# A change to a kernel

A Trainium2 kernel in raw Bass. Each change is traced through the code before it is run; then its result is given, and at the end why.

## The inputs

From the reference program:

~~~python
D_MODEL = 1024
BATCH = 1
SEQ = 256
DEPTH = 2
N_CONV_LAYERS = DEPTH // 2
N_MLA_LAYERS = DEPTH - N_CONV_LAYERS
CONV_WIDTH = 3
V_HEAD_DIM = 128
N_HEADS = D_MODEL // V_HEAD_DIM
QK_NOPE_DIM = 128
QK_ROPE_DIM = 64
KV_LORA_RANK = D_MODEL // 4
Q_LORA_RANK = 3 * D_MODEL // 8
D_FF = -(-8 * D_MODEL // (3 * 256)) * 256
ROPE_THETA = 10000.0
RMS_EPS = 1e-6
Q_BLOCK = 128
DEPTH_2 = 1
EPS = 1e-6
GRID_W = 64
D_MIX = D_MODEL
GLA_HEADS = 4
GLA_DK = 64
GLA_DV = 128
GLA_KEY_WIDTH = GLA_HEADS * GLA_DK
GLA_WIDTH = GLA_HEADS * GLA_DV
GLA_GATE_RANK = 16
GLA_GATE_NORM = 16.0
GLA_CHUNK = 64
ATT_HEADS = 8
ATT_KV_HEADS = 2
ATT_HEAD_DIM = 64
ATT_WIDTH = ATT_HEADS * ATT_HEAD_DIM
ATT_KV_WIDTH = ATT_KV_HEADS * ATT_HEAD_DIM
N_GROUPS = 8
EXPERTS_PER_GROUP = 8
N_EXPERTS = N_GROUPS * EXPERTS_PER_GROUP
TOP_K = 2
D_EXPERT = 512
MOE_BLOCK = 128
D_IN = 2336
_drawn_inputs = setup_inputs
def setup_inputs(seed=0):
    out = dict(first_inputs(seed))
    for name, value in second_inputs(seed + 1).items():
        if name != "x":
            out[name + "_2"] = value
    return out
def setup_inputs(seed=0):
    import zlib
    import numpy as np
    out = dict(_drawn_inputs(seed))
    spreads = {}
    factors = {'conv_ffn_norm_g': 3.571,
     'kv_norm_g': 6.471,
     'kv_latent_norm_g': 5.748,
     'mla_norm_g': 8.0,
     'mla_q_norm_g': 8.0,
     'mla_ffn_norm_g': 3.34,
     'gla_up_fwd_bias_2': 3.766,
     'gla_up_bwd_bias_2': 4.036,
     'gla_out_gain_2': 4.461,
     'q_norm_gain_2': 3.543,
     'k_norm_gain_2': 4.444,
     'att_out_gain_2': 4.831,
     'norm2_gain_2': 2.947,
     'b_group_2': 8.0,
     'b_expert_2': 7.219,
     'final_gain_2': 2.826}
    for name, (base, spread) in spreads.items():
        noise = np.random.default_rng([zlib.crc32(name.encode()), seed]).standard_normal(out[name].shape)
        drawn = base * np.exp(spread * noise) if base else spread * noise
        out[name] = __import__('jax').numpy.asarray(drawn.astype(out[name].dtype))
    for name, factor in factors.items():
        out[name] = (out[name] * factor).astype(out[name].dtype)
    return out
~~~

## The kernel

This version passes the check below. Parts that the changes do not touch are left out, as marked.

~~~python
import concourse.bass as bass
from concourse import mybir
import numpy as np
F32 = mybir.dt.float32
F32R = mybir.dt.float32r
I32 = mybir.dt.int32
U32 = mybir.dt.uint32
ALU = mybir.AluOpType
ACT = mybir.ActivationFunctionType
AX = mybir.AxisListType.X
P = 128
T = 256
TT = T // P
D = 1024
KD = D // P
EPS = 1e-6
# ... lines 17 to 19 left out
HEADS = 8
NOPE = 128
ROPE = 64
VD = 128
QR = 384
# ... lines 25 to 27 left out
AH, AKV, AD = 8, 2, 64
NG, EPG = 8, 8
NE = NG * EPG
DE = 512
CAP = 32
QUAD = P // CAP
BIG_NEG = -3.0e38
# ... lines 35 to 48 left out
U_WIN = U_FFN2 + N_FFN
N_WIN = 10
U_WOUT = U_WIN + N_WIN
U_MOE = U_WOUT + 4
# ... lines 53 to 70 left out
def shape_constants():
    c = np.zeros((P, NCONST), np.float32)
    def put(name, a):
        at, n = CONST[name]
# ... lines 75 to 87 left out
    for tt in range(TT):
        t = tt * P + p
        row, col = (t // 64).astype(np.float32), (t % 64).astype(np.float32)
        ang = np.concatenate([row[:, None] * inv, col[:, None] * inv], axis=1).astype(np.float32)
        at = CONST["ax_cos"][0] + 32 * tt
        c[:, at:at + 32] = np.cos(ang)
        at = CONST["ax_sin"][0] + 32 * tt
# ... lines 95 to 99 left out
def program(nc, a, consts_d, out):
    sems, chained = {}, {}
    def s(name):
        name = chained.get(name, name)
        if name not in sems:
            sems[name] = nc.alloc_semaphore(name)
        return sems[name]
    stages = {}
    for kind, runs in (
            ("acc", [(t, 2) for t in ("cv", "ffn1", "mla", "ffn2", "mix")]),
# ... lines 110 to 120 stand in the diff
                    ("mo", 2)]),
            ("h", [("cv", 3), ("ffn1", 3), ("mla", 3), ("ffn2", 3), ("mix", 3)])):
        base = 0
        for tag, n in runs:
            stages[f"{tag}_{kind}"] = (f"all_{kind}", base)
            base += n
    for sem, runs in (
            ("win_pe", [("logits", 1), ("aqT", 1), ("akT", 1), ("gscores", 1), ("kl_T", 1), ("kv", 1), ("own", 1), ("past", 1)]),
# ... lines 129 to 134 left out
    def mark(name, n):
        sem, base = stages.get(name, (name, 0))
        return s(sem), base + n
# ... lines 138 to 156 left out
    at = nc.lookup_mloc(x_slots).addr
# ... lines 158 to 161 left out
    small = sb("small", [P, 256])
    WORK = 14336
    work = sb("work", [P, WORK])
    ps = nc.alloc_psum_tensor("ps", [P, 8, 512], F32)
# ... lines 166 to 168 left out
    def const(name):
        at, n = CONST[name]
        return cst[:, at:at + n]
    ident = const("ident")
    def col(name, i=0):
        return pcol[:, ROWS[name] + i:ROWS[name] + i + 1]
    def wk(at, n):
        assert at + n <= WORK
        return work[:, at:at + n]
    def bank(b, n=512, at=0):
        return ps[:, b, at:at + n]
    def num(u, i=None):
        return u if i is None else i * RAW + u
    def load(sp, u, unit, i=None):
        src, n = unit
        if u >= RAW:
            sp.wait_ge(s("raw_read"), num(u - RAW + 1, i))
        sp.dma_start(raw[:, u % RAW, 0:n], src).then_inc(s(f"raw_full{u % RAW}"), 16)
    def load_pair(sp, q, unit):
        if q < 2:
            sp.wait_ge(s("raw_read"), U_WIN + (6, 8)[q])
        else:
            sp.wait_ge(s("used"), U_WIN + 6 + q)
        sp.dma_start(ring[:, pair_at(q) + 1, :], unit[0]).then_inc(s(f"raw_full{(U_WOUT + q) % RAW}"), 16)
    def pair_hi(act, q):
        u = U_WOUT + q
        act.wait_ge(s(f"raw_full{u % RAW}"), 16 * (u // RAW + 1))
        act.activation(w_pair[:, pair_at(q), :], ring[:, pair_at(q) + 1, :], ACT.Copy).then_inc(s("hi_done"), 1)
    def pair_lo(dve, q):
        dve.wait_ge(s("hi_done"), U_WOUT + q + 1)
        dve.tensor_tensor(w_pair[:, pair_at(q) + 1, :], ring[:, pair_at(q) + 1, :], w_pair[:, pair_at(q), :].bitcast(F32), ALU.subtract)\
            .then_inc(s("raw_read"), 1)
    def split_hi(act, u, n, i=None):
        rev = u // RAW + 1
        act.wait_ge(s(f"raw_full{u % RAW}"), 16 * rev if i is None else i * 16 + 16 * rev)
        if u >= SPLIT:
            act.wait_ge(s("used"), num(u - SPLIT + 1, i))
        act.activation(w_split[:, u % SPLIT, 0, 0:n], raw[:, u % RAW, 0:n], ACT.Copy).then_inc(s("hi_done"), 1)
    def split_lo(dve, u, n, i=None):
        dve.wait_ge(s("hi_done"), num(u + 1, i))
        dve.tensor_tensor(w_split[:, u % SPLIT, 1, 0:n], raw[:, u % RAW, 0:n],
                          w_split[:, u % SPLIT, 0, 0:n].bitcast(F32), ALU.subtract).then_inc(s("raw_read"), 1)
    def lo_half(dve, u, half):
        n = size[u] // 2
        at = slice(n * half, n * half + n)
        dve.wait_ge(s("hi_done"), u + 1)
        return dve.tensor_tensor(w_split[:, u % SPLIT, 1, at], raw[:, u % RAW, at], w_split[:, u % SPLIT, 0, at].bitcast(F32), ALU.subtract)
    def first_hi(act):
        half = UNIT // 2
        act.wait_ge(s("first_half"), 16)
        act.activation(w_split[:, 0, 0, 0:half], raw[:, 0, 0:half], ACT.Copy).then_inc(s("first_hi"), 1)
        act.wait_ge(s("raw_full0"), 16)
        act.activation(w_split[:, 0, 0, half:UNIT], raw[:, 0, half:UNIT], ACT.Copy).then_inc(s("hi_done"), 1)
    def first_lo(dve):
        half = UNIT // 2
# ... lines 224 to 241 left out
    def keep_busy(pe, n, b):
        for _ in range(n):
            pe.matmul(bank(b), zeros[:, :], zeros[:, None, :].broadcast_to([P, 4, P]), start=True, stop=True, skip_group_check=True)
    def by_channel(pe, u, out_bank, x, i=None, ready=None, halves=False):
# ... lines 246 to 258 left out
        last.then_inc(s("used"), 1)
# ... lines 260 to 262 left out
        for tt in tiles:
# ... lines 264 to 281 left out
        for tt in range(TT):
# ... lines 283 to 315 left out
    sel = sb("sel", [P, TT, P])
# ... lines 317 to 321 left out
    def dve_step(dve, ins):
        steps["dve"] += 1
        ins.then_inc(s("dve_steps"), 1)
        dve.wait_ge(s("dve_steps"), steps["dve"])
    XN = 0
    SQ = (2048, 8448)
    def square(act, tag, q, tt):
        name, value = mark(f"{tag}_ssq", q)
        if value:
            act.wait_ge(name, value)
        x = h[:, tt, :]
        act.activation(wk(SQ[tag == "n2"], D), x, ACT.Square, accum_out=small[:, tt:tt + 1]).then_inc(s("all_ssq"), 1)
    def norm_act(act, tag, after):
        for tt in range(TT):
            act.wait_ge(*after(tt))
            square(act, tag, tt, tt)
    def tile_rstd_pool(pool, tag, q, tt):
        pool.wait_ge(*mark(f"{tag}_mean", q + 1))
        pool.tensor_tensor(small[:, 4 + tt:5 + tt], small[:, 2 + tt:3 + tt], const("half")[:, 0:1], ALU.pow).then_inc(s("all_rstd"), 1)
    def norm_pool(pool, tag):
        for tt in range(TT):
            tile_rstd_pool(pool, tag, tt, tt)
    def tile_rstd_dve(dve, tag, q, tt):
        dve.wait_ge(*mark(f"{tag}_ssq", q + 1))
        dve.tensor_scalar(small[:, 2 + tt:3 + tt], small[:, tt:tt + 1], 1.0 / D, EPS, ALU.mult, ALU.add).then_inc(s("all_mean"), 1)
# ... lines 347 to 350 left out
        for tt in range(TT):
            tile_rstd_dve(dve, tag, tt, tt)
            normed_rows(dve, tt)
    def norm_pe(pe, tag):
        for tt in range(TT):
            pe.wait_ge(*mark(f"{tag}_xn", tt + 1))
            for k in range(KD):
                last = pe.transpose(bank(k // 2, P, (k % 2) * T + tt * P), wk(XN + tt * D + k * P, P), ident)
                if tt == TT - 1 and k % 2:
                    last.then_inc(s("all_T"), 1)
    def turn_rows(pe, prev, tag, tt, ks):
# ... lines 362 to 368 stand in the diff
    def other_rows(pe, prev, tag):
        for ks in (range(4), range(4, KD)):
            turn_rows(pe, prev, tag, 1, ks)
    def squares_act(act, prev, tag, tt):
        act.wait_ge(*mark(f"{prev}_h", (1, 3)[tt]))
        square(act, tag, tt, tt)
    def add_sums(dve, units_done, prev, split=None):
        for q in range(3):
            if split is not None and q % 2 == 0:
                last = lo_half(dve, split, q // 2)
                if q:
                    last.then_inc(s("raw_read"), 1)
            tt, at, n = ((0, 0, D), (1, 0, 512), (1, 512, 512))[q]
            if q < 2:
                dve.wait_ge(*mark(f"{prev}_acc", q + 1))
            else:
                dve.wait_ge(s("used"), units_done)
            src = ps[:, 4 + 2 * tt + at // 512:4 + 2 * tt + (at + n) // 512, :].rearrange("p b n -> p (b n)")
            dve.tensor_tensor(h[:, tt, at:at + n], h[:, tt, at:at + n], src, ALU.add).then_inc(s("all_h"), 1)
    def both_rstd_dve(dve, tag):
        dve.wait_ge(*mark(f"{tag}_ssq", 2))
        dve.tensor_scalar(small[:, 2:4], small[:, 0:2], 1.0 / D, EPS, ALU.mult, ALU.add).then_inc(s("all_mean"), 1)
        dve.wait_ge(*mark(f"{tag}_rstd", 1))
    def both_rstd_pool(pool, tag, at=4):
        pool.wait_ge(*mark(f"{tag}_mean", 1))
        pool.tensor_tensor(small[:, at:at + 2], small[:, 2:4], const("half")[:, 0:1].broadcast_to([P, 2]), ALU.pow).then_inc(s("all_rstd"), 1)
# ... lines 395 to 397 left out
        for tt in range(TT):
# ... lines 399 to 402 left out
        for tt in range(TT):
# ... lines 404 to 476 left out
    def conv_out(pe, j, u):
        pe.wait_ge(s("cv_alo"), j + 1)
        last = by_token(pe, u, ACC, (aT_hi[:, j % 2], aT_lo[:, j % 2]), [0, 1], 2, D, 512, False, j == JC - 1,
                        between=first_rows(pe, "cv", "ffn1") if j == JC - 1 else None)
        last.then_inc(s("used"), 1)
    def conv_act(act):
# ... lines 483 to 488 left out
        for j in range(JC):
            u = conv_first_unit(j)
            def a_hi():
                act.wait_ge(s("cv_y"), 2 * j + 2)
                if j >= 2:
                    act.wait_ge(s("used"), conv_out_unit(j - 2) + 1)
                act.activation(aT_hi[:, j % 2].rearrange("p f t -> p (f t)"), wk(CV + 2048, 512), ACT.Copy)\
                    .then_inc(s("cv_ahi"), 1)
            act.wait_ge(s("used"), u + 1)
            if j:
                act.wait_ge(s("cv_z"), j)
            act.activation(wk(CV, 512), bank(conv_bank(j, 0)), ACT.Copy).then_inc(s("cv_c"), 1)
# ... lines 501 to 513 left out
    def conv_dve(dve):
# ... lines 515 to 523 left out
        for j in range(JC):
# ... lines 525 to 528 left out
            def each(op):
                for f in range(2):
                    last = op(f)
                dve_step(dve, last)
# ... lines 533 to 539 left out
            dve.wait_ge(s("used"), u + 2)
# ... lines 541 to 548 left out
            dve.wait_ge(s("used"), u + 3)
# ... lines 550 to 554 left out
            if j == ROWS_AT:
# ... lines 556 to 559 left out
                dve.tensor_tensor(gain, gain, pcol[:, ROWS["final_norm"]:ROWS["final_norm"] + KD], ALU.mult).then_inc(s("norm1_gain"), 1)
# ... lines 561 to 570 left out
    def ffn_pe(pe, n, base):
        t = f"ffn{n}"
        prev, after = (("cv", "mla"), ("mla", "n1"))[n - 1]
# ... lines 574 to 582 left out
        def down(u, slot_j, jj, i=None, last_block=False):
# ... lines 584 to 586 left out
            last.then_inc(s("used"), 1)
# ... lines 588 to 593 left out
    def ffn_act(act, n, base, prev, gain):
# ... lines 595 to 602 left out
        def a_hi(slot_j, jj, used, i=None):
            act.wait_ge(s(f"{t}_a"), jj)
            if used is not None:
                act.wait_ge(s("used"), num(used, i))
# ... lines 607 to 620 left out
    def ffn_dve(dve, n, base, gain, prev):
# ... lines 622 to 631 left out
        def gate(u, parity, jj0, i=None):
            dve.wait_ge(s("used"), num(u + 1, i))
# ... lines 634 to 636 left out
        def gated(u, parity, jj, jj0, i=None):
            dve.wait_ge(s("used"), num(u + 2, i))
# ... lines 639 to 663 left out
    def rstd_dve(dve, tag, groups, at, n):
# ... lines 665 to 667 left out
        last.then_inc(s("all_mean"), 1)
# ... lines 669 to 688 left out
        for tt in range(TT):
# ... lines 690 to 695 left out
        for c, src in ((c1, ang), (c2, r), (c3, r)):
# ... lines 697 to 806 left out
        def out_unit(q, tiles=range(TT)):
            pe.wait_ge(s("at_lo"), 2 * q + 2)
            last = by_token(pe, u + 10 + q, ACC, xT, [2 * q, 2 * q + 1], 2, D, 512, q == 0, q == 3,
                            between=first_rows(pe, "mla", "ffn2") if q == 3 else None, tiles=tiles)
# ... lines 811 to 820 left out
        for tt in range(TT):
# ... lines 822 to 829 left out
        for half in range(2):
# ... lines 831 to 912 left out
        for half in range(2):
# ... lines 914 to 941 left out
        for tt in range(TT):
# ... lines 943 to 950 left out
        for tt in range(TT):
# ... lines 952 to 956 left out
        for tt in range(TT):
# ... lines 958 to 1027 left out
        dve.tensor_scalar(small[:, 2:4], small[:, 0:2], 1.0 / D, EPS, ALU.mult, ALU.add).then_inc(s("all_mean"), 1)
        for tt in range(TT):
# ... lines 1030 to 1034 left out
        dve.tensor_scalar(small[:, 22:24], small[:, 20:22], 1.0 / D, EPS, ALU.mult, ALU.add).then_inc(s("all_mean"), 1)
        for tt in range(TT):
# ... lines 1037 to 1045 left out
        for tt in range(TT):
# ... lines 1047 to 1051 left out
        pool.tensor_tensor(small[:, 24:26], small[:, 22:24], const("half")[:, 0:1].broadcast_to([P, 2]), ALU.pow).then_inc(s("all_rstd"), 1)
# ... lines 1053 to 1101 left out
        for tt in range(TT):
# ... lines 1103 to 1146 left out
        for tt in range(TT):
# ... lines 1148 to 1167 left out
        for tt in range(TT):
# ... lines 1169 to 1181 left out
        for tt in range(TT):
# ... lines 1183 to 1197 left out
        act_step(act, act.activation(blk(5), blk(3), ACT.Exp, scale=-1.0))
# ... lines 1199 to 1202 left out
        for tt in range(TT):
# ... lines 1204 to 1212 left out
        act.activation(blk(6), blk(2), ACT.Exp, scale=-1.0).then_inc(s("e"), 1)
# ... lines 1214 to 1217 left out
        for tt in range(TT):
# ... lines 1219 to 1225 left out
        for at, first, n in parts:
# ... lines 1227 to 1229 left out
        for at, first, n in parts:
# ... lines 1231 to 1233 left out
        dve.tensor_scalar(small[:, 170:190], small[:, 88:108], 1.0 / AD, EPS, ALU.mult, ALU.add).then_inc(s("all_mean"), 1)
# ... lines 1235 to 1256 left out
        for tt in range(TT):
# ... lines 1258 to 1262 left out
        for tt in range(TT):
# ... lines 1264 to 1266 left out
    def qk_scaled_pool(pool):
        pool.wait_ge(*mark("qkn_rstd", 1))
        groups = wk(QK, 1280).rearrange("p (g c) -> p g c", c=AD)
        pool.tensor_tensor(groups, groups, small[:, 190:210][:, :, None].broadcast_to([P, 20, AD]), ALU.mult).then_inc(s("qk"), 1)
    def win_dve(dve):
# ... lines 1272 to 1278 left out
        dve.wait_ge(s("rb"), rb_turns["n1"])
        dve.wait_ge(s("used"), u + 4)
        dve.tensor_tensor(work[0:16, ZT:ZT + 512].rearrange("p (z t) -> p z t", z=2), ps[0:16, 6, :].rearrange("p (z t) -> p z t", z=2),
                          rb[0:16, None, :].broadcast_to([16, 2, T]), ALU.mult).then_inc(s("zt"), 1)
# ... lines 1283 to 1288 left out
        dve.wait_ge(s("used"), u + 6)
# ... lines 1290 to 1294 left out
            dve.tensor_tensor_scan(chunks(5, 0)[:, g, :], const("ones")[:, 0:CH], chunks(2, 0)[:, g, :], 0.0, ALU.mult, ALU.add)
            last = dve.tensor_tensor_scan(chunks(4, 1)[:, g, :], const("ones")[:, 0:CH], chunks(2, 1)[:, g, :], 0.0, ALU.mult, ALU.add)
# ... lines 1297 to 1333 left out
    def gla_masked_dve(dve):
        dve.wait_ge(s("mask_room"), 1)
        dve.wait_ge(*mark("gscores", 1))
        for d in range(2):
            for half in range(2):
# ... lines 1339 to 1341 left out
                for par in range(2):
                    dst = work[rows, A[(3, 7)[d]]:A[(3, 7)[d]] + 1024].rearrange("p (g c) -> p g c", c=2 * P)[:, :, par * P + 64 * half:par * P + 64 * half + 64]
                    src = ps[rows, 6 + par, 256 * d:256 * d + 256].rearrange("p (g c) -> p g c", c=64)
# ... lines 1345 to 1369 left out
        for tt in range(TT):
# ... lines 1371 to 1381 left out
    def gqa_pe(pe):
# ... lines 1383 to 1389 left out
        def turned(v):
            if v:
                pe.wait_ge(s("apt_read"), v)
            for kk in range(TT):
                for tt in range(TT):
                    last = pe.transpose(bank(P_BANK, P, T * kk + P * tt), xw(PB2 + 512 * (v % 2) + T * tt + P * kk, P), ident)
            last.then_inc(s("aprobs_T"), 1)
# ... lines 1397 to 1405 left out
        def w_out(q):
            by_token(pe, U_WOUT + q, ACC, oT, [2 * q, 2 * q + 1], 2, D, 512, q == 0, q == 3,
                     between=first_rows(pe, "mix", "n2") if q == 3 else None).then_inc(s("used"), 1)
# ... lines 1409 to 1435 left out
        first_w_out(0).then_inc(s("used"), 1)
# ... lines 1437 to 1447 left out
    def gla_rstd_pool(pool):
        for tt in range(TT):
            pool.wait_ge(*mark("g_mean", tt + 1))
            pool.tensor_tensor(small[:, 80 + 4 * tt:84 + 4 * tt], small[:, 72 + 4 * tt:76 + 4 * tt],
                               const("half")[:, 0:1].broadcast_to([P, 4]), ALU.pow).then_inc(s("all_rstd"), 1)
    def gqa_act(act):
        for t in range(AH + 1):
            if t < AH:
# ... lines 1456 to 1459 left out
                for tt in range(TT):
                    last = act.activation(xw(PB2 + 512 * (t % 2) + T * tt, T), bank(t % 2, T, T * tt), ACT.Exp,
                                          bias=small[:, m + tt:m + tt + 1], scale=AD ** -0.5,
                                          accum_out=small[:, m + 2 + tt:m + 3 + tt])
                last.then_inc(s("aexps"), 1)
            if t == 4:
                act.wait_ge(*mark("past", 1))
                act.activation(blk(0), ps[:, 6:8, :].rearrange("p b n -> p (b n)"), ACT.Copy).then_inc(s("past_read"), 1)
            if t >= 1:
# ... lines 1469 to 1472 left out
                act.activation(xw(PT2 + 512 * (v % 2), 512), bank(P_BANK), ACT.Copy).then_inc(s("apt_read"), 1)
            if t == 1:
                act.wait_ge(*mark("kl_T", 1))
                act.activation(blk(6), ps[:, 4:6, :].rearrange("p b n -> p (b n)"), ACT.Copy).then_inc(s("klt"), 1)
            if t == 4:
                for tt in range(TT):
# ... lines 1479 to 1481 left out
                    last.then_inc(s("all_ssq"), 1)
# ... lines 1483 to 1486 left out
        for tt in range(TT):
            last = act.activation(wk(A[2] + 512 * tt, 512), xw(OA + 512 * tt, 512), ACT.Square, accum_out=small[:, 164 + tt:165 + tt])
        last.then_inc(s("all_ssq"), 1)
        pair_hi(act, 2)
        operand_act(act, "mo", "on_T", [(ON_BANK, 2), (ON_BANK + 1, 2)], lambda k: col("att_out", k), oT, first=4)
    def gqa_dve(dve):
# ... lines 1493 to 1502 left out
        def gla_mean(tt):
            dve.wait_ge(*mark("g_ssq", tt + 1))
            dve.tensor_scalar(small[:, 72 + 4 * tt:76 + 4 * tt], small[:, 64 + 4 * tt:68 + 4 * tt], 1.0 / DV, EPS, ALU.mult, ALU.add)\
                .then_inc(s("all_mean"), 1)
# ... lines 1507 to 1535 left out
        for tt in range(TT):
# ... lines 1537 to 1539 left out
        operand_dve(dve, "mo", [(ON_BANK, 2), (ON_BANK + 1, 2)], lambda k: col("att_out", k), oT, first=4)
    XT2, XSTAT = 5120, 4096
    LG, EL, EM = 7168, 7328, 7456
    ONE = 7584
    AA, GATE, RANK, TMP = 7840, 7968, 8096, 8240
    TSEL = 7168
    GU, SI, AT, YS, ST = 8448, 8704, 8832, 9088, 9600
    N2 = 248
# ... lines 1548 to 1643 stand in the diff
        dve.wait_ge(s("gsum"), 2)
        dve.wait_ge(s("vexp"), 2)
        dve_step(dve, dve.tensor_scalar(by_tile(32), by_tile(31), 1.0, None, ALU.add))
        dve.reciprocal(by_tile(33), by_tile(32))
        dve_step(dve, dve.reciprocal(by_tile(34), by_tile(9)))
        dve_step(dve, dve.tensor_tensor(by_tile(36), by_tile(33), by_tile(34), ALU.mult))
        dve_step(dve, dve.tensor_tensor(by_tile(37), by_tile(36), by_tile(31), ALU.mult))
        for tt in range(TT):
            last = dve.tensor_scalar(wk(GATE + NE * tt, NE), wk(ONE + 128 * tt, NE), by_tile(36)[:, tt, :], None, ALU.mult)
        dve_step(dve, last)
        for tt in range(TT):
# ... lines 1655 to 1661 stand in the diff
            last = dve.tensor_scalar(small[:, 131 + q:132 + q], small[:, 130:131], float(CAP * (q + 1)), None, ALU.is_gt)
        dve_step(dve, last)
        dve_step(dve, dve.tensor_reduce(small[:, 140:141], small[:, 131:131 + more], AX, ALU.add))
        dve_step(dve, dve.tensor_scalar(small[:, 141:142], small[:, 140:141], 1.0, None, ALU.add))
        dve.tensor_copy(rounds_i[:, :], small[:, 141:142]).then_inc(s("rounds"), 1)
    T_BANK, X_BANK = 2, 3
    def round_count(eng):
        return eng.value_load(rounds_i[0:1, 0:1], min_val=1, max_val=T // CAP)
# ... lines 1670 to 1711 left out
        at = RAW + 2 * ((U_WOUT + 1 + k - 6) % SPLIT)
# ... lines 1713 to 1715 left out
        at = (wk(XT2, D), wk(XT2 + D, D), frow[:, :], late_consts[:, :])[k]
# ... lines 1717 to 1728 left out
    def moe_sp(sp):
        def first_free(k):
            if k == 0:
                sp.wait_ge(s("raw_read"), U_WOUT)
            elif k == 2:
                sp.wait_ge(*mark("osum", 2))
            elif k in (3, 7):
                sp.wait_ge(s("used"), U_WOUT)
            elif k == 4:
                sp.wait_ge(*mark("on_T", 2))
            else:
                sp.wait_ge(s("used"), U_WOUT + 1 + (1, 5, 8, 6).index(k) if k < 9 else U_MOE)
        def whole(d, at):
            sp.dma_start(slot_of(d), a["moe_units"][bass.ds(at, 1)].rearrange("a p (u n) -> p (a u) n", u=2)).then_inc(landed(d), 16)
        def apart(r):
# ... lines 1744 to 1754 stand in the diff
        def refill(r, d):
            sp.wait_ge(s("moe_read"), r * DOUBLES + last_in(d) + 1)
            whole(d, d)
        def one_round(r):
            if not isinstance(r, int):
# ... lines 1760 to 1775 left out
            sp.dma_start(frow[:, :], a["final_gain_2"][None, :].broadcast_to([P, D])).then_inc(s("rows_loaded"), 16)
# ... lines 1777 to 1788 left out
    def moe_pe(pe):
# ... lines 1790 to 1793 left out
        def up_like(at, d, b, lane, half):
# ... lines 1795 to 1800 left out
            for k in range(4):
                for j in range(QUAD):
                    last = pe.matmul(ps[CAP * j:CAP * j + CAP, b, 0:BLK], xstat[:, 4 * half + k, CAP * lane:CAP * lane + CAP],
                                     w[k][:, j // 2, BLK * (j % 2):BLK * (j % 2) + BLK], start=half == k == 0, stop=half == 1 and k == 3,
                                     skip_group_check=True)
            last.then_inc(s("moe_read"), 1)
        def down_part(w, ks, b, par):
            for k in ks:
                for j in range(QUAD):
                    last = pe.matmul(ps[CAP * j:CAP * j + CAP, b, 0:BLK], astat[par][:, k % 2, k // 2, :], w[:, k, BLK * j:BLK * j + BLK],
                                     start=k == 0, stop=k == 3, skip_group_check=True)
# ... lines 1812 to 1815 left out
        def gather(quad, half, b):
            if half == 0:
                pe.wait_ge(s("sel"), quad + 1)
            for k in range(4 * half, 4 * half + 4):
                for tt in range(TT):
# ... lines 1821 to 1826 stand in the diff
            for c in range(2):
                pe.transpose(bank(b, P, P * c), wk(GU + P * c, P), ident)
            for tt in range(TT):
                last = pe.transpose(bank(b, P, 2 * P + P * tt), wk(TSEL + 256 * par + P * tt, P), ident)
            last.then_inc(s("gu_T"), 1)
        def combine(par, final=False):
            for tt in range(TT):
                for j in range(QUAD):
                    rows = slice(CAP * j, CAP * j + CAP)
                    at = ST + 256 * par + P * tt
                    last = pe.matmul(bank(4 + j, BLK, BLK * tt), work[rows, at:at + P], work[rows, YS + BLK * par:YS + BLK * par + BLK],
                                     start=False, stop=True, skip_group_check=True)
            if final:
                last.then_inc(s("combined"), 1)
        def step(e, E, quad, q, more, at):
            d, par, lane = 3 * q - 1, q % 2, q % QUAD
            if lane == 0:
                pe.wait_ge(s("xa"), quad + 1)
# ... lines 1845 to 1849 left out
            if lane == 0:
                pe.wait_ge(s("xd"), quad + 1)
            up_like(at, d + 1, par, lane, 1)
            if more and lane >= 2:
                if lane == 3:
                    pe.wait_ge(s("xa"), quad + 2)
                gather(quad + 1, lane - 2, X_BANK)
            pe.wait_ge(s("a_mul"), E)
# ... lines 1858 to 1869 stand in the diff
            n = None
            if isinstance(r, int):
                pe.wait_ge(s("rounds"), 1)
                n = round_count(pe)
            one_step(step, r, NE - 2, False)
            at, q = (r, LOOPS), NE - 1 - LOOPS * LOOP
            d = 3 * q - 1
            up_like(at, d, 1, QUAD - 1, 0)
# ... lines 1878 to 1880 left out
            up_like(at, d + 1, 1, QUAD - 1, 1)
# ... lines 1882 to 1895 left out
    def moe_act(act):
        act.activation(small[:, 250:251], cst[:, 0:1], ACT.Silu)
        act.sem_inc(s("y_out"), 1)
        def x_half(quad):
            act.wait_ge(s("x_first"), quad + 1)
# ... lines 1901 to 1903 left out
        def gu_out(at, d, par):
            act.wait_ge(s("moe_read"), doubles_before(at, d + 2))
            act.activation(wk(GU, BLK), bank(par, BLK), ACT.Copy).then_inc(s("gu_read"), 1)
        def turned(E, par, b):
            act.wait_ge(s("gu_T"), E + 1)
            act.activation(wk(ST + 256 * par, 256), bank(b, 256, 256), ACT.Copy)
            act.activation(wk(SI, 128).rearrange("p (c j m) -> p c j m", c=2, j=2),
                           bank(b, 256).rearrange("p (c s j m) -> p c s j m", c=2, s=2, j=2)[:, :, 0, :, :], ACT.Silu).then_inc(s("si"), 1)
        def y_out(at, d, par, b):
            act.wait_ge(s("moe_read"), doubles_before(at, d + 1))
            act.activation(wk(YS + BLK * par, BLK), bank(b, BLK), ACT.Copy).then_inc(s("y_out"), 1)
# ... lines 1915 to 1940 left out
        def last_out(done):
            act.wait_ge(s("moe_read"), done * DOUBLES)
            act.activation(wk(YS + BLK, BLK), bank(0, BLK), ACT.Copy).then_inc(s("y_out"), 1)
# ... lines 1944 to 1950 left out
    def moe_dve(dve):
        gain2 = pcol[:, ROWS["norm2"] + 4:ROWS["norm2"] + 8]
        def column(at, e, tt, n=1):
# ... lines 1954 to 1956 left out
        def select(e, quad):
            for tt in range(TT):
                chosen = dve.tensor_tensor(sel[:, tt, :].rearrange("p (j m) -> p j m", j=QUAD),
                                           const("iota")[:, None, 1:CAP + 1].broadcast_to([P, QUAD, CAP]),
                                           column(RANK, e, tt, QUAD)[:, :, None].broadcast_to([P, QUAD, CAP]), ALU.is_equal)
            chosen.then_inc(s("chosen"), 1)
            dve.wait_ge(s("chosen"), quad + 1)
            for tt in range(TT):
                last = dve.tensor_scalar(sel[:, tt, :], sel[:, tt, :], small[:, N2 + tt:N2 + tt + 1], None, ALU.mult)
            last.then_inc(s("sel"), 1)
# ... lines 1967 to 1972 left out
        def x_half(quad, b):
            dve.wait_ge(s("x_second"), quad + 1)
            dve.tensor_tensor(xstat[:, 4:8, :], bank(b).rearrange("p (k m) -> p k m", k=4),
                              gain2[:, :, None].broadcast_to([P, 4, P]), ALU.mult).then_inc(s("xd"), 1)
# ... lines 1977 to 1980 left out
        def step(e, E, quad, q, more, at):
            par, lane = q % 2, q % QUAD
            if more and lane == 2:
                select(e + 2, quad + 1)
            a_mul(E - 1, 1 - par, T_BANK)
            places(e, par)
            if more and lane == 3:
# ... lines 1988 to 1994 stand in the diff
            places(0, 0)
            for e in range(1, FIRST_STEP):
                one_step(step, r, e, True)
            expert_loop(dve, r, step)
            n = None
            if isinstance(r, int):
# ... lines 2001 to 2006 left out
            dve.tensor_scalar(wk(RANK, 2 * NE), wk(RANK, 2 * NE), -float(CAP), None, ALU.add).then_inc(s("next_ranks"), 1)
# ... lines 2008 to 2015 left out
    def end_act(act, n):
        act.wait_ge(s("combined"), n + 1)
        for tt in range(TT):
            for part in range(2):
                if (tt, part) != (0, 0):
                    act.wait_ge(s("gained_out"), 1 if tt == 0 else 2)
                act.activation(part_of(wk(SQ[0] + D * tt, D), part), part_sums(tt, part), ACT.Square, scale=1.0 / 32,
                               accum_out=small[:, 2 * part + tt:2 * part + tt + 1]).then_inc(s("all_ssq"), 1)
        act.wait_ge(*mark("end_rstd", TT))
        act.activation(h[:, 1, HALF:D], h[:, 1, HALF:D], ACT.Copy, scale=small[:, 7:8]).then_inc(s("result_act"), 1)
        act.wait_ge(s("result_act"), 1)
        act.dma_start(out[0, P:T, HALF:D], h[:, 1, HALF:D]).then_inc(s("stored"), 16)
    def end_pool(pool):
        for tt in range(TT):
            pool.wait_ge(*mark("end_mean", tt + 1))
            pool.tensor_tensor(small[:, 6 + tt:7 + tt], small[:, 4 + tt:5 + tt], const("half")[:, 0:1], ALU.pow).then_inc(s("all_rstd"), 1)
    def end_dve(dve, n):
        def gained(part):
            dve.tensor_tensor(part_of(h[:, 1, :], part), part_sums(1, part), part_of(frow[:, :], part), ALU.mult).then_inc(s("gained_out"), 1)
        def mean(tt):
            dve.wait_ge(*mark("end_ssq", 2 * tt + 2))
            dve.scalar_tensor_tensor(small[:, 4 + tt:5 + tt], small[:, tt:tt + 1], EPS, small[:, 2 + tt:3 + tt], ALU.add, ALU.add)                .then_inc(s("all_mean"), 1)
# ... lines 2038 to 2057 left out
    rowp = sb("rowp", [P, 2 * AD + NG + NE])
    pos_i = sb("pos_i", [P, TT], I32)
    top_i = sb("top_i", [P, 32], U32)
# ... lines 2061 to 2063 left out
    with nc.Block() as block:
# ... lines 2065 to 2107 left out
        def _(pool):
# ... lines 2109 to 2117 left out
            pool.dma_start(wr[:, :, 0:NG], rows_by_chunk(a["w_group_2"][0])).then_inc(s("params"), 16)
            pool.dma_start(wr[:, :, NG:NG + NE], rows_by_chunk(a["w_expert_2"][0])).then_inc(s("params"), 16)
            for at, n, src in ((0, AD, "q_norm_gain_2"), (AD, AD, "k_norm_gain_2"), (2 * AD, NG, "b_group_2"),
                               (2 * AD + NG, NE, "b_expert_2")):
                pool.dma_start(rowp[:, at:at + n], a[src].broadcast_to([P, n])).then_inc(s("rowp"), 16)
            for t in ("ffn1", "mla"):
                both_rstd_pool(pool, t)
            rstd_pool(pool, "latq", 12, 2)
            rstd_pool(pool, "latkv", 16, 2)
            both_rstd_pool(pool, "ffn2")
            pool.wait_ge(*mark("mla_h", 3))
            pool.dma_start(wk(GROW, D), a["final_norm_g"][None, :].broadcast_to([P, D])).then_inc(s("grow"), 16)
            rope_tabs_pool(pool)
            end1_pool(pool)
            qk_rope_pool(pool)
            rstd_pool(pool, "qkn", 170, 20)
            qk_scaled_pool(pool)
# ... lines 2135 to 2141 stand in the diff
            act.dma_start(cst[:, 0:N_EYE], consts_d[:, 0:N_EYE]).then_inc(s("ident_loaded"), 16)
            load_rows(act, FIRST_ROWS)
            conv_act(act)
            ffn_act(act, 1, U_FFN1, "cv", lambda k: col("ffn1_norm", k))
            mla_act(act)
            ffn_act(act, 2, U_FFN2, "mla", lambda k: col("ffn2_norm", k))
# ... lines 2148 to 2180 left out
def packed_weights(v):
# ... lines 2182 to 2193 left out
    plain, turned = heads[:, :, 0:NOPE].reshape(QR, HEADS * NOPE), heads[:, :, NOPE:].reshape(QR, HEADS * ROPE)
# ... lines 2195 to 2236 left out
~~~

## The check

Each version is built for the chip and then run in the instruction-level simulator with its race detector on. The run must end, and the outputs must be finite and agree with the reference within bounds. A version can fail by a data race, a semaphore race, a deadlock, NaN or inf, wrong values, a read of memory that it has not written, or a refusal by the build. The simulator fills memory that was never written with NaN and refuses most reads of bytes that still belong to an earlier tile.

## Change 1, to the kernel above

~~~diff
--- before.py
+++ after.py
@@ -110,11 +110,11 @@
             ("ssq", [("cv", 2), ("ffn1", 2), ("mla", 2), ("latq", 1), ("latkv", 1), ("ffn2", 2), ("end1", 2), ("n1", 2), ("g", 2), ("a", 1),
                      ("n2", 2), ("end", 4)]),
             ("mean", [("cv", 2), ("ffn1", 1), ("mla", 1), ("latq", 1), ("latkv", 1), ("ffn2", 1), ("end1", 1), ("n1", 1), ("qkn", 1), ("g", 2),
-                      ("a", 1), ("n2", 1), ("end", 2)]),
+                      ("a", 1), ("n2", 2), ("end", 2)]),
             ("rstd", [("cv", 2), ("ffn1", 1), ("mla", 1), ("latq", 1), ("latkv", 1), ("ffn2", 1), ("end1", 1), ("n1", 1), ("qkn", 1), ("g", 2),
-                      ("a", 1), ("n2", 1), ("end", 2)]),
+                      ("a", 1), ("n2", 2), ("end", 2)]),
             ("xn", [("cv", 2)]),
-            ("T", [("cv", 4), ("ffn1", 4), ("mla", 4), ("ffn2", 4), ("n1", 4), ("n2", 4)]),
+            ("T", [("cv", 4), ("ffn1", 4), ("mla", 4), ("ffn2", 4), ("n1", 4), ("n2", 8)]),
             ("hi", [("cvx", 4), ("ffn1x", 4), ("mlaq", 4), ("mlax", 4), ("cq", 2), ("cl", 1), ("ffn2x", 4), ("n1x", 4), ("og", 2),
                     ("mo", 2)]),
             ("lo", [("cvx", 4), ("ffn1x", 4), ("mlaq", 4), ("mlax", 4), ("cq", 2), ("cl", 1), ("ffn2x", 4), ("n1x", 4), ("og", 2),
@@ -362,7 +362,7 @@
         pe.wait_ge(*mark(f"{prev}_h", 1 if tt == 0 else 2 + ks[0] // 4))
         for k in ks:
             last = pe.transpose(bank(k // 2, P, (k % 2) * T + tt * P), h[:, tt, k * P:k * P + P], ident)
-            if tt and k % 2:
+            if (tt or tag == "n2") and k % 2:
                 last.then_inc(s("all_T"), 1)
     def first_rows(pe, prev, tag):
         return lambda: turn_rows(pe, prev, tag, 0, range(KD))
@@ -1548,96 +1548,135 @@
     BLK = D // QUAD
     xstat = wk(XSTAT, 1024).rearrange("p (k m) -> p k m", m=P)
     astat = [wk(AT + 128 * b, 128).rearrange("p (c j m) -> p c j m", c=2, m=CAP) for b in range(2)]
-    RANK_BANK, COUNT_BANK = 3, 2
+    RANK_BANK, COUNT_BANK = (0, 2), 2
+    N2_SUM, N2_MEAN = 252, 254
     def residual(pe, parts):
         for j in parts:
             for tt in range(TT):
                 pe.matmul(bank(4 + j, BLK, BLK * tt), ident, h[:, tt, BLK * j:BLK * j + BLK], start=tt == 0, stop=True, skip_group_check=True)
     def router_pe(pe):
-        other_rows(pe, "mix", "n2")
-        for tt in range(TT):
+        def logits(tt):
             for k in range(KD):
-                if tt == 0 and k % 2 == 0:
-                    pe.wait_ge(s(("xt2_act", "xt2_dve")[k // 2 % 2]), k // 4 + 1)
+                if k % 2 == 0:
+                    pe.wait_ge(s(("xt2_act", "xt2_dve")[k // 2 % 2]), 2 * tt + k // 4 + 1)
                 last = pe.matmul(bank(4 + tt, NG + NE), wk(XT2 + T * k + P * tt, P), wr[:, k, :], start=k == 0, stop=k == KD - 1,
                                  skip_group_check=True)
-        last.then_inc(s("rlogits"), 1)
+            last.then_inc(s("rlogits"), 1)
+        pe.wait_ge(s("xt2_act"), 1)
+        pe.wait_ge(s("xt2_dve"), 1)
+        turn_rows(pe, "mix", "n2", 1, range(4))
+        logits(0)
+        turn_rows(pe, "mix", "n2", 1, range(4, KD))
+        logits(1)
         residual(pe, (2, 3))
-        pe.wait_ge(s("gmax"), 1)
-        residual(pe, (0, 1))
-        keep_busy(pe, 4, 1)
+        a0, a1 = wk(AA, NE), wk(AA + NE, NE)
         pe.wait_ge(s("choices"), 1)
-        a0, a1 = wk(AA, NE), wk(AA + NE, NE)
-        pe.matmul(bank(RANK_BANK, NE), const("before"), a0, start=True, stop=True, skip_group_check=True)
-        pe.matmul(bank(RANK_BANK, NE, NE), const("ones"), a0, start=True, stop=False, skip_group_check=True)
-        pe.matmul(bank(RANK_BANK, NE, NE), const("before"), a1, start=False, stop=True, skip_group_check=True).then_inc(s("ranks"), 1)
-        pe.matmul(bank(COUNT_BANK, NE), const("ones"), a0, start=True, stop=False, skip_group_check=True)
-        pe.matmul(bank(COUNT_BANK, NE), const("ones"), a1, start=False, stop=True, skip_group_check=True).then_inc(s("ranks"), 1)
-        keep_busy(pe, 6, 1)
+        pe.matmul(bank(RANK_BANK[0], NE), const("before"), a0, start=True, stop=True, skip_group_check=True).then_inc(s("ranks"), 1)
+        pe.matmul(bank(RANK_BANK[1], NE), const("ones"), a0, start=True, stop=False, skip_group_check=True)
+        pe.wait_ge(s("logits_read"), 1)
+        residual(pe, (0,))
+        keep_busy(pe, 2, 1)
+        pe.wait_ge(s("choices"), 2)
+        pe.matmul(bank(RANK_BANK[1], NE), const("before"), a1, start=False, stop=True, skip_group_check=True).then_inc(s("ranks"), 1)
+        keep_busy(pe, 2, 1)
     def router_act(act):
-        squares_act(act, "mix", "n2", 0)
-        for b in (0, 2):
-            act.wait_ge(*mark("n2_T", b + 1))
+        def squares(tt):
+            act.wait_ge(*mark("mix_h", (1, 3)[tt]))
+            name, value = mark("n2_ssq", tt)
+            act.wait_ge(name, value)
+            act.activation(wk(SQ[1], D), h[:, tt, :], ACT.Square, accum_out=small[:, N2_SUM + tt:N2_SUM + tt + 1]).then_inc(s("all_ssq"), 1)
+        def turned(tt, b):
+            act.wait_ge(*mark("n2_T", 4 * tt + b + 1))
             for q in range(2):
-                last = act.activation(wk(XT2 + 512 * b + T * q, T), bank(b, T, T * q), ACT.Copy, scale=col("norm2", 2 * b + q))
+                last = act.activation(wk(XT2 + 512 * b + T * q + P * tt, P), bank(b, P, T * q + P * tt), ACT.Copy, scale=col("norm2", 2 * b + q))
             last.then_inc(s("xt2_act"), 1)
-        squares_act(act, "mix", "n2", 1)
-        act.wait_ge(s("gmax"), 1)
+        squares(0)
+        turned(0, 0)
+        turned(0, 2)
+        turned(1, 0)
+        squares(1)
+        turned(1, 2)
         for tt in range(TT):
             m = 40 * tt
+            act.wait_ge(s("gmax"), tt + 1)
             act.activation(wk(TMP + 16 * tt, NG), wk(LG + 72 * tt, NG), ACT.Exp, bias=small[:, m + 8:m + 9],
                            accum_out=small[:, m + 9:m + 10]).then_inc(s("gsum"), 1)
-        act.wait_ge(s("vdiff"), 1)
         for tt in range(TT):
             m = 40 * tt
+            act.wait_ge(s("vdiff"), tt + 1)
             act.activation(small[:, m + 31:m + 32], small[:, m + 30:m + 31], ACT.Exp).then_inc(s("vexp"), 1)
     def router_dve(dve):
-        add_sums(dve, U_WOUT + 4, "mix")
-        for b in (1, 3):
-            dve.wait_ge(*mark("n2_T", b + 1))
+        def add_part(q):
+            tt, at, n = ((0, 0, D), (1, 0, 512), (1, 512, 512))[q]
+            if q < 2:
+                dve.wait_ge(*mark("mix_acc", q + 1))
+            else:
+                dve.wait_ge(s("used"), U_MOE)
+            src = ps[:, 4 + 2 * tt + at // 512:4 + 2 * tt + (at + n) // 512, :].rearrange("p b n -> p (b n)")
+            dve.tensor_tensor(h[:, tt, at:at + n], h[:, tt, at:at + n], src, ALU.add).then_inc(s("all_h"), 1)
+        def turned(tt, b):
+            dve.wait_ge(*mark("n2_T", 4 * tt + b + 1))
             for q in range(2):
-                last = dve.tensor_scalar(wk(XT2 + 512 * b + T * q, T), bank(b, T, T * q), col("norm2", 2 * b + q), None, ALU.mult)
+                last = dve.tensor_scalar(wk(XT2 + 512 * b + T * q + P * tt, P), bank(b, P, T * q + P * tt), col("norm2", 2 * b + q), None, ALU.mult)
             last.then_inc(s("xt2_dve"), 1)
-        both_rstd_dve(dve, "n2")
-        dve.wait_ge(s("rlogits"), 1)
+        def mean(tt):
+            dve.wait_ge(*mark("n2_ssq", tt + 1))
+            dve.tensor_scalar(small[:, N2_MEAN + tt:N2_MEAN + tt + 1], small[:, N2_SUM + tt:N2_SUM + tt + 1], 1.0 / D, EPS, ALU.mult, ALU.add)\
+                .then_inc(s("all_mean"), 1)
+        add_part(0)
+        add_part(1)
+        turned(0, 1)
+        turned(0, 3)
+        mean(0)
+        add_part(2)
+        turned(1, 1)
+        mean(1)
+        turned(1, 3)
         iota = const("iota")
-        lg, el = wk(LG, 144).rearrange("p (t n) -> p t n", t=TT), wk(EL, 16)
-        top = top_i[:, :].rearrange("p (t n) -> p t n", t=TT)
-        tiles = range(TT)
-        em = [wk(EM + 64 * tt, 64).rearrange("p (j g) -> p j g", g=NG) for tt in tiles]
-        one_group = wk(TMP + 32, 16).rearrange("p (t g) -> p t g", t=TT)
-        def each(op):
-            for tt in tiles:
-                last = op(tt)
-            dve_step(dve, last)
-        each(lambda tt: dve.scalar_tensor_tensor(lg[:, tt, :], bank(4 + tt, NG + NE), small[:, N2 + tt:N2 + tt + 1], rowp[:, 128:200],
-                                                 ALU.mult, ALU.add))
-        each(lambda tt: dve.max(by_tile(0, 8)[:, tt, :], lg[:, tt, 0:NG]))
-        dve.tensor_scalar(by_tile(8), by_tile(0), -1.0, None, ALU.mult).then_inc(s("gmax"), 1)
-        each(lambda tt: dve.max_index(top[:, tt, 0:8], by_tile(0, 8)[:, tt, :], lg[:, tt, 0:NG]))
-        dve_step(dve, dve.tensor_copy(by_tile(24), top[:, :, 0:1]))
-        dve_step(dve, dve.tensor_tensor(one_group, iota[:, None, 0:NG].broadcast_to([P, TT, NG]), by_tile(24).broadcast_to([P, TT, NG]),
-                                        ALU.is_equal))
-        for tt in tiles:
-            last = dve.tensor_tensor(em[tt], lg[:, tt, NG:72].rearrange("p (g j) -> p j g", g=NG),
-                                     one_group[:, tt, None, :].broadcast_to([P, EPG, NG]), ALU.mult)
-        dve_step(dve, last)
-        dve_step(dve, dve.tensor_reduce(el, wk(EM, 128).rearrange("p (j g) -> p j g", g=NG), AX, ALU.add))
-        each(lambda tt: dve.max(by_tile(16, 8)[:, tt, :], el[:, 8 * tt:8 * tt + 8]))
-        each(lambda tt: dve.max_index(top[:, tt, 8:16], by_tile(16, 8)[:, tt, :], el[:, 8 * tt:8 * tt + 8]))
-        dve_step(dve, dve.tensor_copy(by_tile(26, 2), top[:, :, 8:10]))
-        dve_step(dve, dve.scalar_tensor_tensor(by_tile(28, 2), by_tile(24).broadcast_to([P, TT, 2]), float(EPG), by_tile(26, 2),
-                                               ALU.mult, ALU.add))
-        ones = wk(ONE, 256).rearrange("p (t c n) -> p t c n", t=TT, c=2)
-        dve_step(dve, dve.tensor_tensor(ones, iota[:, None, None, :].broadcast_to([P, TT, 2, NE]),
-                                        by_tile(28, 2)[:, :, :, None].broadcast_to([P, TT, 2, NE]), ALU.is_equal))
-        chosen = wk(AA, 128)
-        dve.tensor_tensor(chosen.rearrange("p (t n) -> p t n", t=TT), ones[:, :, 0, :], ones[:, :, 1, :], ALU.add)\
-            .then_inc(s("choices"), 1)
-        dve.tensor_tensor(by_tile(30), by_tile(17), by_tile(16), ALU.subtract).then_inc(s("vdiff"), 1)
-        dve.wait_ge(s("choices"), 1)
-        dve.wait_ge(s("ranks"), 1)
-        dve_step(dve, dve.scalar_tensor_tensor(wk(RANK, 128), bank(RANK_BANK, 128), 1.0, chosen, ALU.add, ALU.mult))
+        def choose(tt):
+            m = 40 * tt
+            at = lambda c, n=1: small[:, m + c:m + c + n]
+            lg, em = wk(LG + 72 * tt, 72), wk(EM + 64 * tt, NE)
+            other, top = wk(TMP + 32 + NG * tt, NG), top_i[:, 16 * tt:16 * tt + 16]
+            dve.wait_ge(s("rlogits"), tt + 1)
+            dve.wait_ge(*mark("n2_rstd", tt + 1))
+            dve.scalar_tensor_tensor(lg, bank(4 + tt, NG + NE), small[:, N2 + tt:N2 + tt + 1], rowp[:, 128:200], ALU.mult, ALU.add)\
+                .then_inc(s("logits_read"), 1)
+            dve.wait_ge(s("logits_read"), tt + 1)
+            dve_step(dve, dve.max(at(0, 8), lg[:, 0:NG]))
+            dve_step(dve, dve.max_index(top[:, 0:8], at(0, 8), lg[:, 0:NG]))
+            dve_step(dve, dve.tensor_copy(at(24), top[:, 0:1]))
+            dve_step(dve, dve.tensor_scalar(other, iota[:, 0:NG], at(24), 1.0, ALU.is_equal, ALU.subtract))
+            dve_step(dve, dve.scalar_tensor_tensor(em.rearrange("p (g j) -> p g j", g=NG), other[:, :, None].broadcast_to([P, NG, EPG]), -BIG_NEG,
+                                                   lg[:, NG:72].rearrange("p (g j) -> p g j", g=NG), ALU.mult, ALU.add))
+            dve_step(dve, dve.max(at(16, 8), em))
+            dve_step(dve, dve.max_index(top[:, 8:16], at(16, 8), em))
+            dve_step(dve, dve.tensor_copy(at(28, 2), top[:, 8:10]))
+            ones = wk(ONE + 2 * NE * tt, 2 * NE).rearrange("p (c n) -> p c n", c=2)
+            dve_step(dve, dve.tensor_tensor(ones, iota[:, None, 0:NE].broadcast_to([P, 2, NE]), at(28, 2)[:, :, None].broadcast_to([P, 2, NE]),
+                                            ALU.is_equal))
+            dve.tensor_tensor(wk(AA + NE * tt, NE), ones[:, 0, :], ones[:, 1, :], ALU.add).then_inc(s("choices"), 1)
+        def gates(tt):
+            m = 40 * tt
+            at = lambda c, n=1: small[:, m + c:m + c + n]
+            dve.tensor_scalar(at(8), at(0), -1.0, None, ALU.mult).then_inc(s("gmax"), 1)
+            dve.tensor_tensor(at(30), at(17), at(16), ALU.subtract).then_inc(s("vdiff"), 1)
+        def first_select(tt):
+            dve.wait_ge(s("choices"), tt + 1)
+            dve.wait_ge(s("ranks"), tt + 1)
+            dve_step(dve, dve.scalar_tensor_tensor(wk(RANK + NE * tt, NE), bank(RANK_BANK[tt], NE), 1.0, wk(AA + NE * tt, NE), ALU.add, ALU.mult))
+            dve.tensor_tensor(sel[:, tt, :].rearrange("p (j m) -> p j m", j=QUAD), iota[:, None, 1:CAP + 1].broadcast_to([P, QUAD, CAP]),
+                              wk(RANK + NE * tt, QUAD)[:, :, None].broadcast_to([P, QUAD, CAP]), ALU.is_equal)\
+                .then_inc(s(("first_chosen", "chosen")[tt]), 1)
+            dve.wait_ge(s(("first_chosen", "chosen")[tt]), 1)
+            dve.tensor_scalar(sel[:, tt, :], sel[:, tt, :], small[:, N2 + tt:N2 + tt + 1], None, ALU.mult)\
+                .then_inc(s(("sel_first", "sel")[tt]), 1)
+        choose(0)
+        choose(1)
+        first_select(0)
+        first_select(1)
+        gates(0)
+        gates(1)
     def by_tile(at, n=1):
         return small[:, 0:80].rearrange("p (t c) -> p t c", c=40)[:, :, at:at + n]
     def choices_dve(dve):
@@ -1655,7 +1694,7 @@
             last = dve.scalar_tensor_tensor(wk(GATE + NE * tt, NE), wk(ONE + 128 * tt + NE, NE), by_tile(37)[:, tt, :],
                                             wk(GATE + NE * tt, NE), ALU.mult, ALU.add)
         dve_step(dve, last)
-        dve.wait_ge(s("ranks"), 2)
+        dve.wait_ge(s("ranks"), 3)
         dve_step(dve, dve.tensor_reduce(small[:, 130:131], bank(COUNT_BANK, NE), AX, ALU.max))
         more = T // CAP - 1
         for q in range(more):
@@ -1744,11 +1783,11 @@
             def chunk(dst, k, n):
                 sp.dma_start(dst, a["moe_units"][APART, :, D * k:D * (k + n)]).then_inc(landed(APART), 16)
             if isinstance(r, int):
-                sp.wait_ge(s("rlogits"), 1)
+                sp.wait_ge(s("rlogits"), TT)
             chunk(wk(XT2, 2 * D), 0, 2)
             chunk(late_consts[:, :], 3, 1)
             if isinstance(r, int):
-                sp.wait_ge(s("choices"), 1)
+                sp.wait_ge(s("choices"), TT)
             else:
                 sp.wait_ge(s("rows_loaded"), r * 16)
             chunk(frow[:, :], 2, 1)
@@ -1821,6 +1860,14 @@
                     last = pe.matmul(bank(b, P, (k % 4) * P), h[:, tt, P * k:P * k + P], sel[:, tt, :],
                                      start=tt == 0, stop=tt == 1, skip_group_check=True)
             last.then_inc(s(("x_first", "x_second")[half]), 1)
+        def first_gather(tt):
+            pe.wait_ge(s(("sel_first", "sel")[tt]), 1)
+            for half, b in enumerate((X_BANK, 1)):
+                for k in range(4 * half, 4 * half + 4):
+                    last = pe.matmul(bank(b, P, (k % 4) * P), h[:, tt, P * k:P * k + P], sel[:, tt, :],
+                                     start=tt == k % 4 == 0, stop=tt == 1, skip_group_check=True)
+                if tt:
+                    last.then_inc(s(("x_first", "x_second")[half]), 1)
         def turn(E, par, b):
             pe.wait_ge(s("gu_read"), E + 1)
             pe.wait_ge(s("tsel"), E + 1)
@@ -1858,12 +1905,22 @@
             down(at, d + 2, T_BANK, 1 - par)
         def one_round(r):
             g, quad = r * NE, r * QUADS
-            gather(quad, 0, X_BANK)
-            gather(quad, 1, 1)
+            if isinstance(r, int):
+                first_gather(0)
+                first_gather(1)
+                for tt in range(TT):
+                    last = pe.matmul(bank(COUNT_BANK, NE), const("ones"), wk(AA + NE * tt, NE), start=tt == 0, stop=tt == 1, skip_group_check=True)
+                last.then_inc(s("ranks"), 1)
+            else:
+                gather(quad, 0, X_BANK)
+                gather(quad, 1, 1)
             pe.wait_ge(s("xa"), quad + 1)
             up_like((r, 0), 0, 0, 0, 0)
             pe.wait_ge(s("xd"), quad + 1)
             up_like((r, 0), 1, 0, 0, 1)
+            if isinstance(r, int):
+                pe.wait_ge(s("logits_read"), TT)
+                residual(pe, (1,))
             for e in range(1, FIRST_STEP):
                 one_step(step, r, e, True)
             expert_loop(pe, r, step)
@@ -1988,7 +2045,8 @@
                 x_half(quad + 1, X_BANK)
         def one_round(r):
             g, quad = r * NE, r * QUADS
-            select(0, quad)
+            if not isinstance(r, int):
+                select(0, quad)
             x_half(quad, 1)
             if isinstance(r, int):
                 choices_dve(dve)
@@ -2135,7 +2193,10 @@
             mask_room_pool(pool)
             gla_rstd_pool(pool)
             rstd_pool(pool, "a", 166, 2)
-            both_rstd_pool(pool, "n2", N2)
+            for tt in range(TT):
+                pool.wait_ge(*mark("n2_mean", tt + 1))
+                pool.tensor_tensor(small[:, N2 + tt:N2 + tt + 1], small[:, N2_MEAN + tt:N2_MEAN + tt + 1], const("half")[:, 0:1], ALU.pow)\
+                    .then_inc(s("all_rstd"), 1)
             end_pool(pool)
         @block.scalar
         def _(act):
~~~

### Trace

1. The hunks, in order.
- Stage table: `n2` gets 2 `mean`, 2 `rstd` and 8 `T`.
- `turn_rows`: tile 0 of `n2` now increments `all_T` for odd k.
- Router constants: `RANK_BANK=(0,2)`, plus `small` 252..255.
- `router_pe`: per-tile turns and logits, rank matmuls split, residual parts moved.
- `router_act`: per-tile squares, half-width copies, `gmax`/`vdiff` counted per tile.
- `router_dve`: `add_part`, `turned`, `mean`, `choose`, `first_select`, `gates`.
- `choices_dve`: waits `ranks` 3.
- `moe_sp`: `rlogits` and `choices` waited at 2.
- `moe_pe`: `first_gather` (banks 3 and 1), count matmuls in bank 2, residual part 1.
- `moe_dve`: `select(0)` skipped in round 0.
- Pool: two `pow` instructions for `n2`.

2. Stage counts. `n2` has T increments from tile 0 (k=1,3,5,7) and tile 1 (the same), 8 in all. `n2` is last in the T list, so no base moves. `mean`: `mean(0)`, `mean(1)` give 2. `rstd`: the Pool loop gives 2. `end` bases rise by 1 each and match. `ssq` stays 2, from `squares(0)` and `squares(1)`. `all_h` gets 3 from `add_part(0..2)`. All agree.

3. Turns against reads of banks 0..3. Tile 0 uses columns 0..127 and 256..383 of each bank; tile 1 uses the others in the same banks, so a PE write beside an ACT or DVE read would collide. PE waits `xt2_act` 1 (bank 0 read) and `xt2_dve` 1 (bank 1 read) before k=0..3 of tile 1, which write banks 0 and 1. `logits(0)` waits act 1, dve 1, act 2, dve 2, so banks 2 and 3 are read before `turn_rows(..., range(4, KD))`. For tile 1, `turned(1, b)` waits `n2_T` 5, 6, 7, 8, each attached to the last transpose into bank b. No overlap.

4. Can the three queues block? ACT: squares(0), T1, T3, T5, squares(1) on h 3, T7. DVE: acc 1, acc 2, T2, T4, ssq 1, `used` U_MOE, T6, ssq 2, T8. PE: tile 0 turns inside `by_token` need only h 1; then xt2 (1,1), h 2, T5 and T6; `logits(0)` needs xt2 (2,2), which need only T1..T4; then h 3, which needs `used`, already incremented. `logits(1)` waits act 3, dve 3, act 4, dve 4. T7 and T8 precede that on PE. `mean(1)` needs squares(1), which needs h 3 and T5. No cycle.

5. Accumulator banks. `logits(0)` writes bank 4: `add_part(0)` read banks 4 and 5, and PE has waited h 2. `logits(1)` writes bank 5, after h 3. `residual(2,3)` writes banks 6 and 7; `add_part(1)` and `(2)` read these, with h 3 waited. `residual(0)` rewrites bank 4 after `logits_read` 1, attached to the DVE read of bank 4. `residual(1)` rewrites bank 5 after `logits_read` 2. Its `start` clears bits once, before the steps and their `combine` with `start=False`. Closed.

6. Does the earlier T increment let a write fall on live data? Formerly `n2_T` 1 came after all of `by_token` for q=3. Now `turned(0,0)` may write work 5120..5248 and 5376..5504 while tile 1 of that product still reads `oT` and the weight pair. The weight pair is in `w_pair`, apart from `work` as named. The placement of `oT` is in left-out lines, so this stays open. The older readers of XT2 on PE lie before the transposes, and the Trainium skill's page "TensorE: Matmul & The Clock Gate" states that matmuls complete in program order.

7. The choice arithmetic. `other` = (iota == group) − 1, so 0 or −1. `em` = other·3.0e38 + logit: the chosen group keeps its logits, others are near −3e38, finite in fp32. `max` over 64 returns the group's 8 experts; `max_index` returns g·8+j because `em` is in the order of `lg[:, NG:72]`. Formerly the index was `by_tile(24)*8 + by_tile(26)`: same number. Columns per tile: 0..7, 8, 9, 16..23, 24, 28, 29, 30, 31, disjoint. LG ends 7312, EM 7456..7584, ONE to 7840, AA to 7968, TMP+48 = 8288: disjoint. Each dependent DVE pair has a `dve_step` wait or a wait on a semaphore of its own, such as `logits_read` or `choices`. One pointer scalar with an immediate is allowed.

8. Do `N2_SUM` and `N2_MEAN` collide? N2 is 248, 249; the Silu warm-up writes 250; 252..255 fit in the width 256. `choose(0)` overwrites `small` 0..7 while tile 1 statistics may be pending, and those now live at 253 and 255. Sums are written by ACT before `n2_ssq`, means by DVE before `n2_mean`, and N2+tt by Pool before `n2_rstd` tt+1, which `choose` waits.

9. Ranks. Bank 0 gets before·a0, `ranks` 1. Bank 2 gets ones·a0 with start, then after `choices` 2 before·a1 without start, `ranks` 2. Between them PE touches banks 4 and 1 only, so bank 2's bits stand. Bank 0 was read by `turned(1,0)` (act 3), bank 2 by `turned(1,2)` (act 4), and bank 1 of `keep_busy` by `turned(1,1)` (dve 3). DVE reads bank 0 while PE is in 2, 4 or 1; it reads bank 2 after `ranks` 2 while PE is in 1 or 3. No collision.

10. `first_gather`. `start=tt == k % 4 == 0` is true for tt=0 and k=0 or 4 only. The Trainium skill's page "PSUM — Partial Sum Buffer" says a start clears the bits of the whole bank, so later column blocks find clear bits and overwrite; starting each block at tt=0 would also do, but restarting at tt=1 would not. With tt=1 no start occurs and all four blocks add. Bank 3 was released by dve 4. `x_first` comes at k=3, then `x_second` at k=7, both with tt=1. ACT reads bank 3 while PE writes bank 1.

11. Counts carried into the rounds. `first_select(1)` gives `sel` 1 and `chosen` 1; the next `select(.., 1)` waits `chosen` 2 and gives `sel` 2; `gather(1, ..)` waits 2. Tile 0 uses its own `first_chosen` and `sel_first`. While PE reads `sel[:, 0]`, DVE writes `sel[:, 1]`. RANK columns 0..3 of each tile are the four first experts.

12. Count matmuls. They overwrite bank 2 after PE waited `sel` 1, which follows the DVE read of bank 2 for ranks. `ranks` 3 releases `choices_dve`. DVE's preceding `x_half(quad, 1)` needs only `x_second`, already issued by PE. PE's `xa` wait needs ACT past `gmax` 2 and `vdiff` 2, given by `gates`, which need `ranks` 2 only. No cycle. `up_like` then writes bank 0, read by DVE before `sel_first`.

13. SP overwrites XT2 after `rlogits` 2, that is after `logits(1)`'s last matmul, and `frow` after `choices` 2. `gates` reads only `small`; ACT's Exp reads LG, and TSEL covers LG only after `choices_dve` waited `gsum` 2 and `vexp` 2. Closed.

14. Weighing. No printed line gives a fault. The riskiest new access in PSUM is tile 1's transpose into banks tile 0 is read from; `pe.wait_ge(s("xt2_act"), 1)`, its `xt2_dve` twin and the waits in `logits(0)` close it. The open point is the earlier XT2 write beside `oT`, whose place is not printed. The forecast is a pass, with a possible data race there as the remainder.

Verdict before the run: it passes the check (chance of passing: 77 in 100).

### Result

The version passed the check. It also gave the right result on a Trainium2 chip.

## Why change 1 passed

A near version failed with a data race:

~~~text
PsumBankConflict: PSUM bank conflict (core 0): DVE READ(ps) and the earlier PE WRITE(ps) both use PSUM bank 0, partitions 0-31, and nothing orders them: the earlier instruction is PE instruction #4698 and engine DVE is only synchronized with PE instructions through #4697.
Prior Instruction I-6273 :  PE Matmult out=[dt.float32@ps_set+64:[[4096, 128], [1, 64]]] in=[dt.float32@work_set+7840:[[14336, 128], [1, 64]], dt.float32@cst_set+322:[[1186, 128], [1, 128]]] start_tensor_calc=True stop_tensor_calc=False tile_size=(128, 128) tile_position=(0, 0) 
[cut]
~~~

From that version to this one:

~~~diff
--- before.py
+++ after.py
@@ -1549,5 +1549,5 @@
     xstat = wk(XSTAT, 1024).rearrange("p (k m) -> p k m", m=P)
     astat = [wk(AT + 128 * b, 128).rearrange("p (c j m) -> p c j m", c=2, m=CAP) for b in range(2)]
-    RANK_BANK, COUNT_BANK = 0, 2
+    RANK_BANK, COUNT_BANK = (0, 2), 2
     N2_SUM, N2_MEAN = 252, 254
     def residual(pe, parts):
@@ -1572,13 +1572,11 @@
         a0, a1 = wk(AA, NE), wk(AA + NE, NE)
         pe.wait_ge(s("choices"), 1)
-        pe.matmul(bank(RANK_BANK, NE), const("before"), a0, start=True, stop=True, skip_group_check=True).then_inc(s("ranks"), 1)
-        pe.matmul(bank(RANK_BANK, NE, NE), const("ones"), a0, start=True, stop=False, skip_group_check=True)
+        pe.matmul(bank(RANK_BANK[0], NE), const("before"), a0, start=True, stop=True, skip_group_check=True).then_inc(s("ranks"), 1)
+        pe.matmul(bank(RANK_BANK[1], NE), const("ones"), a0, start=True, stop=False, skip_group_check=True)
         pe.wait_ge(s("logits_read"), 1)
         residual(pe, (0,))
         keep_busy(pe, 2, 1)
         pe.wait_ge(s("choices"), 2)
-        pe.matmul(bank(RANK_BANK, NE, NE), const("before"), a1, start=False, stop=True, skip_group_check=True).then_inc(s("ranks"), 1)
-        pe.matmul(bank(COUNT_BANK, NE), const("ones"), a0, start=True, stop=False, skip_group_check=True)
-        pe.matmul(bank(COUNT_BANK, NE), const("ones"), a1, start=False, stop=True, skip_group_check=True).then_inc(s("ranks"), 1)
+        pe.matmul(bank(RANK_BANK[1], NE), const("before"), a1, start=False, stop=True, skip_group_check=True).then_inc(s("ranks"), 1)
         keep_busy(pe, 2, 1)
     def router_act(act):
@@ -1667,5 +1665,5 @@
             dve.wait_ge(s("choices"), tt + 1)
             dve.wait_ge(s("ranks"), tt + 1)
-            dve_step(dve, dve.scalar_tensor_tensor(wk(RANK + NE * tt, NE), bank(RANK_BANK, NE, NE * tt), 1.0, wk(AA + NE * tt, NE), ALU.add, ALU.mult))
+            dve_step(dve, dve.scalar_tensor_tensor(wk(RANK + NE * tt, NE), bank(RANK_BANK[tt], NE), 1.0, wk(AA + NE * tt, NE), ALU.add, ALU.mult))
             dve.tensor_tensor(sel[:, tt, :].rearrange("p (j m) -> p j m", j=QUAD), iota[:, None, 1:CAP + 1].broadcast_to([P, QUAD, CAP]),
                               wk(RANK + NE * tt, QUAD)[:, :, None].broadcast_to([P, QUAD, CAP]), ALU.is_equal)\
@@ -1868,5 +1866,5 @@
                 for k in range(4 * half, 4 * half + 4):
                     last = pe.matmul(bank(b, P, (k % 4) * P), h[:, tt, P * k:P * k + P], sel[:, tt, :],
-                                     start=tt == 0, stop=tt == 1, skip_group_check=True)
+                                     start=tt == k % 4 == 0, stop=tt == 1, skip_group_check=True)
                 if tt:
                     last.then_inc(s(("x_first", "x_second")[half]), 1)
@@ -1911,4 +1909,7 @@
                 first_gather(0)
                 first_gather(1)
+                for tt in range(TT):
+                    last = pe.matmul(bank(COUNT_BANK, NE), const("ones"), wk(AA + NE * tt, NE), start=tt == 0, stop=tt == 1, skip_group_check=True)
+                last.then_inc(s("ranks"), 1)
             else:
                 gather(quad, 0, X_BANK)
~~~

The change most easily breaks where DVE reads tile 0's ranks while PE is already working on tile 1's. `ranks` reaches 1 on the matmul into `bank(RANK_BANK[0], NE)`. The next PE matmul, `const("ones")` with `a0`, carries no increment, and DVE reads after `ranks` 1. `RANK_BANK, COUNT_BANK = (0, 2), 2` puts that matmul in bank 2, away from the DVE read of bank 0.

In the near version both outputs were in bank 0. The message names the write at `ps_set+64`, from `work_set+7840` (`a0`), as PE #4698, with DVE synchronized only through #4697, the matmul carrying `ranks` 1. The columns are disjoint, but the PSUM skill page forbids two engines in one bank and quadrant at once, whatever the columns.

Bank 2 then also holds tile 1's ranks, so the count matmuls moved behind `first_gather(1)`. Its wait on `sel` follows the DVE read of bank 2.

The near version also had `start=tt == 0` in `first_gather`. By the PSUM page each such start clears the whole bank's bits. After tile 0 only the last of four blocks per bank keeps them, so tile 1 would overwrite the other three. `start=tt == k % 4 == 0` avoids that. That wrong-value outcome was not run on its own.

The trace in hindsight. The forecast was right. Step 9 decided it: the two ranks lie in banks 0 and 2, and PE is elsewhere during each DVE read. Step 12 placed the count matmuls after the read of bank 2.

Step 10 is false where it says "starting each block at tt=0 would also do". All four blocks of a bank are written for tile 0 before tile 1, so the starts at k%4 = 1, 2 and 3 clear the earlier blocks' bits, and tile 1 overwrites three of the four sums. The step's verdict on the printed line stands.

Step 6 rested on left-out lines for the place of `oT`. The pass with the race detector on settles that doubt for the simulator; the chip run shows only a right result.

To carry over. When a rank or partial result is handed to another engine earlier, check that no later matmul without a covering wait writes the same PSUM bank, even in other columns. When the tile loop moves outside the block loop, recheck which starts clear the whole bank's bits.
